# A change to a kernel

A Trainium2 kernel in raw Bass. Each change is traced through the code before it is run; then its result is given, and at the end why.

## The inputs

From the reference program:

~~~python
D_MODEL = 1024
BATCH = 1
SEQ = 512
DEPTH = 1
N_MEM = 256
XATTN_HEADS = 4
XATTN_HEAD_DIM = D_MODEL // XATTN_HEADS
D_FF = 2816
GLA_HEADS = 4
GLA_DK = 64
GLA_DV = 128
GLA_KEY_W = GLA_HEADS * GLA_DK
GLA_VAL_W = GLA_HEADS * GLA_DV
GATE_RANK = 16
GATE_TAU = 16.0
CHUNK = 64
CONV_W = 512
CONV_K = 3
D_MIX = GLA_VAL_W + CONV_W
EPS = 1e-6
IN_SPLITS = (GLA_KEY_W, GLA_KEY_W, GLA_VAL_W, GLA_VAL_W, GATE_RANK, GATE_RANK,
             CONV_W, CONV_W, CONV_W)
D_IN = sum(IN_SPLITS)
DEPTH_2 = 2
N_EVEN = (DEPTH_2 + 1) // 2
N_ODD = DEPTH_2 // 2
QBLK = 128
MASK_VALUE = -1e30
A_WIDTH = D_MODEL // 2
A_HEAD_DIM = 64
A_HEADS = A_WIDTH // (2 * A_HEAD_DIM)
B_WIDTH = D_MODEL - A_WIDTH
POOL_WINDOWS = (2, 4, 8, 16)
B_GROUPS = len(POOL_WINDOWS)
B_GROUP_DIM = B_WIDTH // B_GROUPS
AB_IN = 3 * A_WIDTH + B_WIDTH
C_HEAD_DIM = 64
C_Q_HEADS = D_MODEL // C_HEAD_DIM
C_KV_HEADS = 2
C_GROUP = C_Q_HEADS // C_KV_HEADS
C_WINDOW = 128
CONV_W_2 = 3
_drawn_inputs = setup_inputs
def setup_inputs(seed=0):
    out = dict(first_inputs(seed))
    for name, value in second_inputs(seed + 1).items():
        if name != "x":
            out[name + "_2"] = value
    return out
def setup_inputs(seed=0):
    import zlib
    import numpy as np
    out = dict(_drawn_inputs(seed))
    spreads = {}
    factors = {'ffn1_norm': 3.495,
     'gla_norm': 6.329,
     'conv_b': 4.015,
     'xattn_norm': 8.0,
     'mem_norm': 8.0,
     'ffn2_norm': 6.273,
     'a_q_norm_2': 5.639,
     'a_k_norm_2': 5.542,
     'a_lambda_2': 4.231,
     'a_sub_norm_2': 5.094,
     'c_norm_2': 8.0,
     'c_q_norm_2': 8.0,
     'c_k_norm_2': 8.0,
     'f_norm_2': 3.187,
     'f_conv_b_2': 3.303,
     'c_sinks_2': 51.675}
    for name, (base, spread) in spreads.items():
        noise = np.random.default_rng([zlib.crc32(name.encode()), seed]).standard_normal(out[name].shape)
        drawn = base * np.exp(spread * noise) if base else spread * noise
        out[name] = __import__('jax').numpy.asarray(drawn.astype(out[name].dtype))
    for name, factor in factors.items():
        out[name] = (out[name] * factor).astype(out[name].dtype)
    return out
~~~

## The kernel

This version passes the check below. Parts that the changes do not touch are left out, as marked.

~~~python
from contextlib import ExitStack
from math import exp as host_exp
import numpy as np
import concourse.bass as bass
from concourse import mybir
F32 = mybir.dt.float32
F32R = mybir.dt.float32r
I32 = mybir.dt.int32
ALU = mybir.AluOpType
ACT = mybir.ActivationFunctionType
AX = mybir.AxisListType
P = 128
T = 512
TB = T // P
D = 1024
DT = D // P
D_FF = 2816
FT = D_FF // P
M = 256
MB = M // P
EPS = 1e-6
HALF = P // 2
CHUNK = 64
NCHUNK = T // CHUNK
GLA_HEADS = 4
# ... lines 26 to 31 stand in the diff
RAW_SLOTS = 4
SPLIT_SLOTS = 4
AHEAD = 3
PAD = 16
FFN_UNITS = 2 * FT + DOWN_UNITS * DT
STAGES = [("ffn1", FFN_UNITS), ("mix", 33), ("xattn", 32), ("ffn2", FFN_UNITS), ("ab", 24),
          ("glu0", FFN_UNITS), ("swa", 18), ("glu1", FFN_UNITS)]
FIRST_UNIT = {}
UNITS = 0
for _name, _n in STAGES:
    FIRST_UNIT[_name] = UNITS
# ... lines 43 to 53 left out
def own(engine, instruction, sem, value):
    instruction.then_inc(sem, 1)
    engine.wait_ge(sem, value)
class Chip:
    def __init__(self, nc, ctx, units):
        self.nc, self.ctx, self.units, self.shared = nc, ctx, units, {}
        self.sb = lambda name, shape, dt=F32: ctx.enter_context(nc.sbuf_tensor(name, shape, dt))
        self.sem = lambda name: ctx.enter_context(nc.semaphore(name))
        self.psum = ctx.enter_context(nc.psum_tensor("psum", [P, 8, T], F32))
# ... lines 63 to 70 left out
        self.x_hi = self.sb("x_hi", [P, DT, T], F32R)
        self.x_lo = self.sb("x_lo", [P, DT, T], F32R)
        self.square = self.sb("square", [P, 2, T])
        self.square_sum = self.sb("square_sum", [P, T])
        self.root = self.sb("root", [P, T])
        self.rstd = self.sb("rstd", [P, T])
        self.root_col, self.rstd_col = self.sb("root_col", [P, 2 * TB]), self.sb("rstd_col", [P, 2 * TB])
# ... lines 78 to 80 left out
        self.row_d = self.sb("row_d", [P, T])
        self.columns = self.sb("columns", [P, N_COLUMNS])
        self.ident = self.sb("ident", [P, P])
# ... lines 84 to 89 stand in the diff
        self.x_landed = [self.sem(f"x_landed_{m}") for m in range(DT)]
        self.x_updated = self.sem("x_updated")
        self.x_hi_ready = self.sem("x_hi_ready")
        self.x_lo_ready = self.sem("x_lo_ready")
        self.x_squared = self.sem("x_squared")
        self.x_summed = self.sem("x_summed")
        self.stat_ready = self.sem("stat_ready")
# ... lines 97 to 102 stand in the diff
        return self.shared[name]
    def column(self, name, i=0, n=1):
        return self.columns[:, COLUMNS[name][0] + i:COLUMNS[name][0] + i + n]
    def bank(self, b):
        return self.psum[:, b, :]
    def load_program(self, sp, stream):
        dma = self.nc.sync.dma_start
        turns = self.units // RAW_SLOTS
        def load(u, slot):
            sp.wait_ge(self.w_lo_ready, u - (RAW_SLOTS - 1))
# ... lines 113 to 119 left out
    def split_hi(self, u, place):
# ... lines 121 to 126 left out
        act.activation(self.w_hi[:, place % SPLIT_SLOTS, :], self.w_raw[:, place % RAW_SLOTS, :],
                       ACT.Copy).then_inc(self.w_hi_ready, 1)
    def split_ahead(self, u, place):
        self.split_hi(u + AHEAD, place + AHEAD)
    def split_lo_program(self, pool):
        def lower(u, place):
            pool.wait_ge(self.w_hi_ready, u + 1)
            raw, split = place % RAW_SLOTS, place % SPLIT_SLOTS
            pool.tensor_tensor(self.w_lo[:, split, :], self.w_raw[:, raw, :],
                               self.w_hi[:, split, :].bitcast(F32), ALU.subtract).then_inc(self.w_lo_ready, 1)
# ... lines 137 to 142 left out
    def products(self, out, u, place, hi, lo, first=True, last=True, tiles=UNIT_TILES, k0=0, width=P,
# ... lines 144 to 148 left out
        for j in order:
            if x_needed is not None:
                pe.wait_ge(self.x_lo_ready, DT * x_needed + j + 1)
# ... lines 152 to 159 left out
    def token_products(self, outs, u, hi, lo, k_tiles, width, first, last):
# ... lines 161 to 164 left out
        for j, k in enumerate(k_tiles):
            for (b, c), out in outs.items():
                rows = slice(b * P, (b + 1) * P)
                at = j * width + c * step
# ... lines 169 to 174 left out
class Norm:
    def __init__(self, chip, n, gain, split_n, source, bank=4):
        self.c, self.n, self.gain, self.split_n, self.source, self.stat_bank = chip, n, gain, split_n, source, bank
    def done(self, m):
        return DT * self.n + m + 1
    def vector_update(self, m, factor=None, y=None, y_units=None):
        c, dve = self.c, self.c.nc.vector
        if y_units is not None:
            dve.wait_ge(c.units_done, y_units)
# ... lines 184 to 218 stand in the diff
        for b in range(TB):
            mm = pe.matmul(c.psum[:, self.stat_bank, 2 * b:2 * b + 2], c.square_sum[:, b * P:(b + 1) * P],
                           c.ones[:, 0:2], start=True, stop=True)
        mm.then_inc(c.stat_ready, 1)
    def scalar_root(self):
        c, act = self.c, self.c.nc.scalar
        act.wait_ge(c.stat_ready, self.n + 1)
        act.activation(c.root_col[:], c.psum[:, self.stat_bank, 0:2 * TB], ACT.Sqrt, scale=1.0 / D, bias=c.eps[:]
                       ).then_inc(c.root_ready, 1)
    def vector_rstd_col(self):
        c, dve = self.c, self.c.nc.vector
        dve.wait_ge(c.root_ready, self.n + 1)
        own(dve, dve.reciprocal(c.rstd_col[:], c.root_col[:]), c.rstd_col_ready, self.n + 1)
    def tensor_spread(self):
        c, pe = self.c, self.c.nc.tensor
        pe.wait_ge(c.rstd_col_ready, self.n + 1)
        for b in range(TB):
            mm = pe.transpose(c.psum[:, self.stat_bank, b * P:(b + 1) * P],
                              c.rstd_col[:, 2 * b:2 * b + 1].to_broadcast([P, P]), c.ident[:])
        mm.then_inc(c.rstd_spread, 1)
    def vector_rstd(self):
        c, dve = self.c, self.c.nc.vector
# ... lines 241 to 246 stand in the diff
        self.name, self.norm, self.next, self.scale, self.conv = name, norm, following, scale, conv
        self.u0 = FIRST_UNIT[name]
        with ExitStack() as scope:
            sb = lambda n, shape, dt=F32: scope.enter_context(c.nc.sbuf_tensor(f"{name}_{n}", shape, dt))
            self.h_hi = sb("hidden_hi", [P, FT, T], F32R)
            self.h_lo = sb("hidden_lo", [P, FT, T], F32R)
        self.done = FT * ["ffn1", "ffn2", "glu0", "glu1"].index(name)
        self.conv_done = 0 if conv is None else FT * conv
        sem = lambda n: c.shared_sem(f"ffn_{n}")
        self.gate_scaled, self.up_scaled = sem("gate_scaled"), sem("up_scaled")
        self.gate_mid, self.up_mid = sem("gate_mid"), sem("up_mid")
        self.gate_conv, self.up_conv = sem("gate_conv"), sem("up_conv")
        self.silu_ready = sem("silu_ready")
        self.hidden_ready = sem("hidden_ready")
        self.hidden_hi_ready, self.hidden_lo_ready = sem("hidden_hi_ready"), sem("hidden_lo_ready")
    def tensor(self, pe):
        c, u0 = self.c, self.u0
        def pair(i, peeled):
            for j in range(2):
                f = i * 2 + j
                for part in range(2):
                    if not peeled:
                        pe.wait_ge((self.gate_scaled, self.up_scaled)[part], f + (self.done - 1))
# ... lines 270 to 277 left out
        hidden = lambda k: pe.wait_ge(self.hidden_lo_ready, self.done + k + 1)
        d0 = u0 + 2 * FT
        group = SPLIT_SLOTS
        def down(i, peeled):
            for j in range(group):
                if not peeled:
                    pe.wait_ge(c.x_updated, i * group + (j + 1 + DT * self.next.n - group))
# ... lines 285 to 292 left out
    def scalar(self, act):
        c, u0 = self.c, self.u0
        def gated(f, place):
            c.split_ahead(f * 2 + u0, place)
            c.split_ahead(f * 2 + (u0 + 1), place + 1)
            if self.conv is None:
                act.wait_ge(self.gate_scaled, f + (self.done + 1))
                act.activation(c.row_c[:], c.row_c[:], ACT.Silu).then_inc(self.silu_ready, 1)
            else:
                for part, scaled, mid, row, out in ((0, self.gate_scaled, self.gate_mid, c.row_a, c.row_c),
                                                    (1, self.up_scaled, self.up_mid, c.row_b, c.row_d)):
                    if part == 1:
                        self.wait_if(act, self.hidden_hi_ready, f + self.done)
                    act.wait_ge(scaled, f + (self.done + 1))
                    act.activation(out[:], row[:, PAD:PAD + T], ACT.Identity,
                                   bias=self.table(f"f_conv_b{self.conv}", f, part * FT),
                                   scale=self.table(f"f_conv{self.conv}", f, (4 + part) * FT)).then_inc(mid, 1)
                act.wait_ge(self.gate_conv, f * 2 + (2 * self.conv_done + 2))
                act.activation(c.row_c[:], c.row_c[:], ACT.Silu).then_inc(self.silu_ready, 1)
            act.wait_ge(self.hidden_ready, f + (self.done + 1))
            act.activation(self.tile(self.h_hi, f), self.row3(c.row_d), ACT.Copy).then_inc(self.hidden_hi_ready, 1)
# ... lines 314 to 339 left out
    def vector(self, dve):
        c = self.c
        def gated(f, j):
# ... lines 343 to 347 left out
            dve.wait_ge(c.units_done, f * 2 + (self.u0 + 1))
            own(dve, dve.tensor_tensor(gate_row, gate_bank, c.rstd[:], ALU.mult), self.gate_scaled, f + (self.done + 1))
            dve.wait_ge(c.units_done, f * 2 + (self.u0 + 2))
            self.wait_if(dve, self.hidden_hi_ready, f + self.done)
# ... lines 352 to 361 left out
            dve.wait_ge(self.silu_ready, f + (self.done + 1))
# ... lines 363 to 376 left out
class Tally:
    def __init__(self, chip, name):
        self.sem, self.value = chip.sem(name), 0
    def own(self, engine, instruction):
        self.value += 1
        own(engine, instruction, self.sem, self.value)
class Out:
    def __init__(self, chip, u0, following, hi, lo, order, waits, banks=(4, 5, 6, 7)):
        self.c, self.u0, self.next, self.hi, self.lo = chip, u0, following, hi, lo
        self.order, self.waits, self.banks = order, waits, banks
# ... lines 387 to 406 left out
class Mix:
# ... lines 408 to 412 left out
    def __init__(self, chip, norm, following):
        c = self.c = chip
        self.norm, self.u0 = norm, FIRST_UNIT["mix"]
# ... lines 416 to 433 left out
        sem = lambda n: c.sem(f"mix_{n}")
# ... lines 435 to 462 left out
    def tensor(self, pe):
        c, norm = self.c, self.norm
# ... lines 465 to 472 left out
        def scores(s):
# ... lines 474 to 477 left out
            for hh in range(2):
                rows = slice(HALF * hh, HALF * hh + HALF)
                for b in range(TB):
                    at = slice(b * P, (b + 1) * P)
# ... lines 482 to 486 left out
            for b in range(TB):
                at = slice(b * P, (b + 1) * P)
# ... lines 489 to 505 left out
        def outputs(s):
# ... lines 507 to 511 left out
            for hh in range(2):
                rows = slice(HALF * hh, HALF * hh + HALF)
                head = 2 * p + hh
                for b in range(TB):
                    at = slice(b * P, (b + 1) * P)
                    pe.matmul(c.psum[:, 6 + hh, at], self.v[:, b, head * P:(head + 1) * P],
                              self.att[:, d, hh, at], start=d == 0 and b == 0, stop=False, skip_group_check=True)
                for n in range(1, NCHUNK) if d == 0 else range(NCHUNK - 1):
                    at = slice(n * CHUNK, (n + 1) * CHUNK)
# ... lines 521 to 583 left out
    def scalar(self, act):
        c, norm = self.c, self.norm
# ... lines 586 to 613 left out
        def squared(h):
# ... lines 615 to 618 left out
        def stat_root(h):
            act.wait_ge(self.stat_done, h + 1)
            act.activation(self.o_root[:, h, :], c.psum[:, 2 + h % 2, 0:2 * TB], ACT.Sqrt, scale=1.0 / P,
                           bias=c.eps[:]).then_inc(self.stat_root, 1)
# ... lines 623 to 635 left out
        for s in range(4):
# ... lines 637 to 642 left out
            act.activation(c.row_d[:], c.row_a[:, PAD:PAD + T], ACT.Identity, scale=c.column("conv_w", 4 + s),
                           bias=c.column("conv_b", s)).then_inc(self.conv_mid, 1)
# ... lines 645 to 671 left out
    def vector(self, dve):
        c, norm, chain = self.c, self.norm, self.vector_steps
# ... lines 674 to 736 left out
        def rstd(h):
# ... lines 738 to 810 left out
class Turns:
    def __init__(self, chip, name, turns):
        self.c, self.turns = chip, turns
        self.read = Tally(chip, f"{name}_turn_read")
    def index(self, turn):
        return self.turns.index(turn)
    def bank(self, turn):
        return self.c.bank(self.index(turn) % 2)
# ... lines 819 to 824 left out
class CrossAttention:
# ... lines 826 to 829 left out
    SCALE = 256 ** -0.5
    def __init__(self, chip, norm, following):
        c = self.c = chip
        self.norm, self.u0 = norm, FIRST_UNIT["xattn"]
        with ExitStack() as scope:
            sb = lambda n, shape, dt=F32: scope.enter_context(c.nc.sbuf_tensor(f"xattn_{n}", shape, dt))
            self.mixed_hi, self.mixed_lo = sb("mixed_hi", [P, DT, T], F32R), sb("mixed_lo", [P, DT, T], F32R)
            self.mem = sb("mem", [P, DT, M])
            self.mem_hi, self.mem_lo = sb("mem_hi", [P, DT, M], F32R), sb("mem_lo", [P, DT, M], F32R)
            self.k = sb("k", [P, DT, M])
            self.v = sb("v", [P, MB, D])
            self.q = sb("q", [P, 2, 2, T])
            self.p = sb("p", [P, TB, M])
            self.p_turned = sb("p_turned", [P, MB, T])
            self.mem_sum, self.mem_rstd = sb("mem_sum", [P, M]), sb("mem_rstd", [P, M])
            self.mem_col = sb("mem_col", [P, MB])
            self.most, self.bias, self.sums = sb("most", [P, TB]), sb("bias", [P, TB]), sb("sums", [P, TB])
            self.mem_squares = self.k
        sem = lambda n: c.sem(f"xattn_{n}")
        self.mem_landed, self.mem_hi_ready, self.mem_lo_ready = sem("mem_landed"), sem("mem_hi_ready"), sem("mem_lo_ready")
        self.mem_squared, self.mem_summed, self.mem_stat = sem("mem_squared"), sem("mem_summed"), sem("mem_stat")
        self.mem_root_ready, self.mem_rstd_ready = sem("mem_root_ready"), sem("mem_rstd_ready")
        self.mem_turned, self.mem_col_ready = sem("mem_turned"), sem("mem_col_ready")
        self.v_ready = sem("v_ready")
        self.scores_done, self.max_ready, self.exp_done = sem("scores_done"), sem("max_ready"), sem("exp_done")
        self.p_ready, self.p_turned_done = sem("p_ready"), sem("p_turned_done")
        self.copied_by_scalar, self.copied_by_vector = sem("copied_by_scalar"), sem("copied_by_vector")
        self.values_done = sem("values_done")
        self.mixed_hi_ready, self.mixed_lo_ready = sem("mixed_hi_ready"), sem("mixed_lo_ready")
        self.steps = Tally(c, "xattn_vector_steps")
        self.turns = Turns(c, "xattn", self.TURNS)
        self.out = Out(c, self.u0 + len(self.UNITS), following, self.mixed_hi, self.mixed_lo,
                       list(range(DT)), {k: (self.mixed_lo_ready, k + 1) for k in range(DT)})
# ... lines 863 to 866 left out
    def tensor(self, pe):
        c, norm, turns = self.c, self.norm, self.turns
# ... lines 869 to 891 left out
        def values(h):
# ... lines 893 to 896 left out
            for t in range(2):
                for j in range(MB):
                    at = (2 * h + t) * P
# ... lines 900 to 943 left out
    def scalar(self, act):
        c, norm = self.c, self.norm
        def ahead(name):
            c.split_ahead(self.unit(name), self.unit(name))
        def exps(h):
# ... lines 949 to 951 left out
            for b in range(TB):
                act.activation(self.p[:, b, :], c.psum[:, 2 + b // 2, (b % 2) * M:(b % 2 + 1) * M], ACT.Exp,
                               bias=self.bias[:, b:b + 1], scale=self.SCALE, accum_out=self.sums[:, b:b + 1]
# ... lines 955 to 999 left out
        c, norm, turns, chain = self.c, self.norm, self.turns, self.steps
# ... lines 1001 to 1080 left out
class DiffPool:
    HEADS = 4
    UNITS = ["k0", "q0", "v0", "v1", "v2", "v3", "k1", "q1", "u0", "k2", "q2", "u1", "k3", "q3", "u2", "u3"]
    EXTRAS = {0: ["k1", "q1"], 1: ["u0", "stats1"], 2: ["k2", "knorm1"], 3: ["q2"],
              4: ["pool0", "stats2"], 5: ["u1", "knorm2"], 6: ["k3", "ostat0"], 7: ["q3", "onorm0"],
# ... lines 1086 to 1094 stand in the diff
            self.v = sb("v", [P, TB, T])
            self.q, self.k = sb("q", [P, 2, T]), sb("k", [P, 2, T])
            self.bias = sb("bias", [P, self.HEADS, T + 3 * P])
# ... lines 1098 to 1112 left out
        sem = lambda n: c.sem(f"ab_{n}")
# ... lines 1114 to 1116 left out
        self.squared, self.stat_done, self.root_ready = sem("squared"), sem("stat_done"), sem("head_root_ready")
# ... lines 1118 to 1131 left out
    def loads(self, queue, bias, lam, pool_w, counts):
        for buffer, source in ((self.bias, bias), (self.lam_in, lam), (self.pool_w, pool_w), (self.counts, counts)):
            queue.dma_start(buffer[:], source).then_inc(self.consts, 16)
# ... lines 1135 to 1146 left out
    def tensor(self, pe):
        c, norm, turns = self.c, self.norm, self.turns
# ... lines 1149 to 1151 left out
        def stats(h):
            for m, name in enumerate((f"kstat{h}", f"qstat{h}")):
                pe.wait_ge(self.squared, 2 * h + m + 1)
# ... lines 1155 to 1196 left out
        def turn_att(n):
# ... lines 1198 to 1201 left out
            for b in range(i + 1):
                at = slice(b * P, (b + 1) * P)
                mm = pe.transpose(c.psum[:, 6, at], self.att[:, at], c.ident[:])
            mm.then_inc(self.att_turned_done, 1)
        def values(n):
            h, i = divmod(n, TB)
            pe.wait_ge(self.att_copied, n + 1)
            if i == 0 and h >= 1:
                pe.wait_ge(self.o_copied, h)
            for b in range(i + 1):
# ... lines 1212 to 1224 stand in the diff
                             [2 * n, 2 * n + 1], T, n == 0, n == 3)
            if n == 1:
# ... lines 1227 to 1232 stand in the diff
        for n in range(4 * TB):
            todo = self.extras(n)
            for kind, h in todo:
                if kind in ("k", "q", "u"):
                    project(f"{kind}{h}")
                elif kind != "stats":
                    {"pool": pool, "ostat": ostat, "knorm": knorm, "onorm": onorm}[kind](h)
# ... lines 1240 to 1252 left out
    def scalar(self, act):
        c, norm, turns = self.c, self.norm, self.turns
        def ahead(name):
            c.split_ahead(self.unit(name), self.unit(name))
        def square(h, n, buffer, name):
# ... lines 1258 to 1260 left out
            act.activation(c.square[:, n, :], buffer[:, h % 2, :], ACT.Square).then_inc(self.squared, 1)
        def roots(h):
# ... lines 1263 to 1265 left out
            act.activation(self.k_root[:], turns.bank(f"kstat{h}")[:, 0:2 * TB], ACT.Sqrt, scale=1.0 / HALF, bias=c.eps[:]
                           ).then_inc(self.root_ready, 1)
# ... lines 1268 to 1270 left out
            act.activation(self.q_root[:], turns.bank(f"qstat{h}")[:, 0:2 * TB], ACT.Sqrt, bias=self.eps64[:]
                           ).then_inc(self.root_ready, 1)
        def exps(n):
            act.wait_ge(self.max_ready, n + 1)
            keys = (n % TB + 1) * P
            for m in range(2):
                act.activation(self.s[:, n % 2, m, 0:keys], self.s[:, n % 2, m, 0:keys], ACT.Exp,
                               bias=self.negated[:, n % 2, m:m + 1], accum_out=self.sums[:, n % 2, m:m + 1]
                               ).then_inc(self.exp_done, 1)
        def copy_turned(n):
# ... lines 1281 to 1284 left out
            act.activation(self.att_turned[:].rearrange("p b q -> p (b q)")[:, 0:keys], c.psum[:, 6, 0:keys],
                           ACT.Copy).then_inc(self.att_copied, 1)
# ... lines 1287 to 1290 left out
        def ostat(h):
# ... lines 1292 to 1294 left out
            act.activation(self.o_root[:], turns.bank(f"ostat{h}")[:, 0:2 * TB], ACT.Sqrt, scale=1.0 / P,
                           bias=c.eps[:]).then_inc(self.o_root_ready, 1)
        def onorm(h):
            turns.wait_read(act, f"onorm{h}")
            act.activation(self.mixed_hi[:, h, :], self.o[:], ACT.Copy).then_inc(self.mixed_hi_ready, 1)
        def square_o(h):
            act.wait_ge(self.o_copied, h + 1)
# ... lines 1302 to 1310 stand in the diff
        act.wait_ge(self.lam_products, 1)
        act.activation(self.lam[:, 0:2], self.lam[:, 0:2], ACT.Exp).then_inc(self.lam_exp, 1)
        ahead("v0")
        square(0, 0, self.k, "k0")
        square(0, 1, self.q, "q0")
        ahead("v1")
        ahead("v2")
        act.wait_ge(c.rstd_ready, norm.n + 1)
# ... lines 1319 to 1344 left out
    def vector(self, dve):
        c, norm, turns, chain = self.c, self.norm, self.turns, self.steps
# ... lines 1347 to 1351 left out
        def stats(h):
            dve.wait_ge(self.root_ready, 2 * h + 1)
# ... lines 1354 to 1356 left out
            dve.wait_ge(self.root_ready, 2 * h + 2)
# ... lines 1358 to 1362 left out
        def u(g):
# ... lines 1364 to 1367 left out
            source, target = row_a, row_b
            for level in range(g + 1):
                chain.own(dve, dve.tensor_tensor(target(0), source(0), source(1 << level), ALU.add))
                source, target = target, source
# ... lines 1372 to 1392 left out
        def maxima(n):
# ... lines 1394 to 1397 left out
            for m in range(2):
                dve.wait_ge(self.scores_done, 2 * n + m + 1)
                dve.scalar_tensor_tensor(
                    self.s[:, n % 2, m, 0:keys], c.psum[:, 2 + n % 2 * 2 + m, 0:keys],
                    self.q_rstd[:, h % 2, 2 * i + m:2 * i + m + 1],
                    self.bias[:, h, (3 - i) * P:4 * P], ALU.mult, ALU.add).then_inc(self.scores_read, 1)
# ... lines 1404 to 1407 left out
        def attention(n):
# ... lines 1409 to 1415 left out
                dve.wait_ge(self.att_turned_done, n)
            own(dve, dve.scalar_tensor_tensor(self.att[:, 0:keys], p0, self.shares[:, 0:1], p1, ALU.mult, ALU.add),
                self.att_ready, n + 1)
# ... lines 1419 to 1428 stand in the diff
        chain.own(dve, dve.memset(self.eps64[:], HALF * EPS))
        dve.wait_ge(self.consts, 64)
        pairs = self.lam_in[:].rearrange("p (a b) f -> p a b f", b=2)
        chain.own(dve, dve.tensor_tensor(c.row_c[:, 0:P].rearrange("p (a f) -> p a f", a=2), pairs[:, :, 0, :],
                                         pairs[:, :, 1, :], ALU.mult))
        own(dve, dve.tensor_reduce(self.lam[:, 0:2], c.row_c[:, 0:P].rearrange("p (a f) -> p a f", a=2), AX.X,
                                   ALU.add), self.lam_products, 1)
        chain.own(dve, dve.tensor_tensor(self.qk_gain[:], c.column("a_q_norm"), c.column("a_k_norm"), ALU.mult))
        chain.own(dve, dve.tensor_scalar(self.sub_gain[:], c.column("a_sub_norm"), 1.0 - self.LAMBDA_INIT, None,
                                         ALU.mult))
        dve.wait_ge(self.lam_exp, 1)
        chain.own(dve, dve.tensor_scalar(self.lam[:, 2:3], self.lam[:, 1:2], self.lam[:, 0:1], self.LAMBDA_INIT,
# ... lines 1441 to 1446 stand in the diff
                self.v_ready, b + 1)
        maxima(0)
# ... lines 1449 to 1466 left out
class WindowAttention:
# ... lines 1468 to 1472 left out
    def __init__(self, chip, norm, following):
        c = self.c = chip
        self.norm, self.u0 = norm, FIRST_UNIT["swa"]
        turns = ["k", "q0", "q1", "kstat", "qstat0"]
        for n in range(4 * TB):
            turns += [f"{kind}{t}" for kind, t in self.extras(n) if kind == "q"]
            turns += [f"values{n - 2}"] if n >= 2 else []
            turns += [f"{kind}{g}" for kind, g in self.extras(n) if kind == "qstat"]
        turns += [f"values{4 * TB - 2}", f"values{4 * TB - 1}"]
        with ExitStack() as scope:
            sb = lambda n, shape, dt=F32: scope.enter_context(c.nc.sbuf_tensor(f"swa_{n}", shape, dt))
            self.mixed_hi, self.mixed_lo = sb("mixed_hi", [P, DT, T], F32R), sb("mixed_lo", [P, DT, T], F32R)
            self.k, self.v = sb("k", [P, T]), sb("v", [P, TB, P])
            self.q = sb("q", [P, 4, T])
            self.bias = sb("bias", [P, 16, 2 * P])
            self.s = sb("s", [P, 3, 4, 2 * P])
            self.p_turned = sb("p_turned", [P, 2, 4, 2, P])
            self.q_root, self.q_rstd = sb("q_root", [P, 2, 2 * TB]), sb("q_rstd", [P, DT, 2 * TB])
            self.most, self.negated = sb("most", [P, 4]), sb("negated", [P, 2, 4])
            self.sink, self.sums, self.shares = sb("sink", [P, 2, 4]), sb("sums", [P, 2, 4]), sb("shares", [P, 4])
            self.qk_gain, self.eps64 = sb("qk_gain", [P, 1]), sb("eps64", [P, 1])
        sem = lambda n: c.sem(f"swa_{n}")
        self.consts = sem("consts_landed")
        self.v_ready = sem("v_ready")
        self.squared, self.stat_done, self.root_ready = sem("squared"), sem("stat_done"), sem("head_root_ready")
        self.k_ready = sem("k_ready")
        self.scores_done, self.scores_read, self.max_ready = sem("scores_done"), sem("scores_read"), sem("max_ready")
        self.exp_done, self.p_ready, self.p_turned_done = sem("exp_done"), sem("p_ready"), sem("p_turned_done")
        self.copied_by_scalar, self.copied_by_vector = sem("copied_by_scalar"), sem("copied_by_vector")
        self.values_done, self.mixed_hi_ready = sem("values_done"), sem("mixed_hi_ready")
        self.steps = Tally(c, "swa_vector_steps")
        self.turns = Turns(c, "swa", turns)
        self.out = Out(c, self.u0 + len(self.UNITS), following, self.mixed_hi, self.mixed_lo,
                       list(range(DT)), {k: (self.turns.read.sem, turns.index(f"values{4 * (k // 2) + 3}") + 1)
                                         for k in range(DT)})
    def loads(self, queue, bias):
        queue.dma_start(self.bias[:], bias).then_inc(self.consts, 16)
# ... lines 1510 to 1515 left out
    def tensor(self, pe):
        c, norm, turns = self.c, self.norm, self.turns
# ... lines 1518 to 1520 left out
        def key_stat():
            pe.wait_ge(self.squared, 1)
            pe.matmul(turns.take(pe, "kstat"), c.block_ones[:], c.square[:, 0, :], start=True, stop=True
                      ).then_inc(self.stat_done, 1)
        def query_stats(g):
            bank = turns.take(pe, f"qstat{g}")
            for t in range(2 * g, 2 * g + 2):
                pe.wait_ge(self.squared, t + 2)
                for b in range(TB):
                    at = (t % 2 * TB + b) * 2
# ... lines 1531 to 1548 left out
        def turn_p(n):
# ... lines 1550 to 1554 left out
            for head in range(4):
                for b in range(len(blocks)):
                    at = (head % 2 * 2 + b) * P
# ... lines 1558 to 1601 left out
    def scalar(self, act):
        c, norm, turns = self.c, self.norm, self.turns
        def ahead(name):
            c.split_ahead(self.unit(name), self.unit(name))
        def square(n, source, name):
# ... lines 1607 to 1616 left out
        def exps(n):
            width = len(self.keys(n)[0]) * P
            act.wait_ge(self.max_ready, n + 1)
            for head in range(4):
                act.activation(self.s[:, n % 3, head, 0:width], self.s[:, n % 3, head, 0:width], ACT.Exp,
                               bias=self.negated[:, n % 2, head:head + 1],
# ... lines 1623 to 1646 left out
        act.activation(c.root[:], turns.bank("kstat"), ACT.Sqrt, scale=1.0 / HALF, bias=c.eps[:]
                       ).then_inc(self.root_ready, 1)
# ... lines 1649 to 1671 left out
    def vector(self, dve):
        c, norm, turns, chain = self.c, self.norm, self.turns, self.steps
# ... lines 1674 to 1676 left out
        def query_rstd(g):
            dve.wait_ge(self.root_ready, g + 2)
# ... lines 1679 to 1688 left out
        def maxima(n):
# ... lines 1690 to 1695 left out
            for head in range(4):
                t, half = divmod(head, 2)
                dve.scalar_tensor_tensor(
                    self.s[:, n % 3, head, 0:width], c.psum[:, 2 + n % 2 * 2 + half, t * 2 * P:t * 2 * P + width],
                    self.q_rstd[:, 2 * g + t, 2 * i + half:2 * i + half + 1],
                    self.bias[:, 4 * g + head, first:first + width], ALU.mult, ALU.add).then_inc(self.scores_read, 1)
# ... lines 1702 to 1725 left out
        def lower(n):
            g, i = divmod(n, TB)
            at = slice(i * P, (i + 1) * P)
# ... lines 1729 to 1743 left out
        dve.wait_ge(self.root_ready, 1)
# ... lines 1745 to 1761 left out
        self.out.vector(dve)
def block_program(nc, stream, x_in, columns, squares, masks, gate_w, mem, ab_bias, lam,
                  pool_w, counts, swa_bias, out, upto):
# ... lines 1765 to 1774 stand in the diff
        if "mix" in upto:
            mix = Mix(c, norms[1], norms[2])
            stages.append(mix)
        if "xattn" in upto:
            xattn = CrossAttention(c, norms[2], norms[3])
            stages.append(xattn)
# ... lines 1781 to 1794 stand in the diff
            for m in range(0, DT, 2):
                sp.dma_start(c.x[:, m, :], x_in[m]).then_inc(c.x_landed[m], 16)
            for u in range(RAW_SLOTS):
                sp.dma_start(c.w_raw[:, u, :], stream[u]).then_inc(c.w_landed[u], 16)
# ... lines 1799 to 1804 stand in the diff
        @block.scalar
        def _(act):
            act.dma_start(c.columns[:], columns).then_inc(c.columns_landed, 16)
# ... lines 1808 to 1814 left out
            for stage in stages:
# ... lines 1816 to 1818 left out
                    stage.loads(act, mem)
                if isinstance(stage, DiffPool):
                    stage.loads(act, ab_bias, lam, pool_w, counts)
# ... lines 1822 to 1837 stand in the diff
                norms[0].vector_split(m)
            for stage in stages:
                stage.vector(dve)
# ... lines 1841 to 1853 left out
    both = np.stack([feature_units(gate), feature_units(up)], 1).reshape(-1, P, UNIT)
    return [both, down_units(down)]
UPTO = tuple(name for name, _ in STAGES)
def pack(a):
# ... lines 1858 to 1868 left out
    conv = np.stack([features(cg), features(xv), features(bg)], 1).reshape(-1, P, UNIT)
# ... lines 1870 to 1937 left out
def kernel(**inputs):
    import numpy as _np
    import concourse.bacc as _bacc
# ... lines 1941 to 1947 stand in the diff
    r = _run(nc, [arrays], core_ids=[0])
    return r.results[0]["out"].reshape(D, T).T.reshape(1, T, D)
~~~

## The check

Each version is built for the chip and then run in the instruction-level simulator with its race detector on. The run must end, and the outputs must be finite and agree with the reference within bounds. A version can fail by a data race, a semaphore race, a deadlock, NaN or inf, wrong values, a read of memory that it has not written, or a refusal by the build. The simulator fills memory that was never written with NaN and refuses most reads of bytes that still belong to an earlier tile.

## Change 1, to the kernel above

~~~diff
--- before.py
+++ after.py
@@ -26,6 +26,7 @@
 GATE_TAU = 16.0
 GLA_DK = 64
 MASKED = 1e34
+STAGE_GAP = 32
 UNIT_TILES = 8
 UNIT = UNIT_TILES * P
 DOWN_UNITS = -(-FT // UNIT_TILES)
@@ -84,6 +85,11 @@
         self.ones = self.sb("ones", [P, P])
         self.block_ones = self.sb("block_ones", [P, P])
         self.eps = self.sb("eps", [P, 1])
+        self.eps_squared = self.sb("eps_squared", [P, 1])
+        self.stat_mix = self.sb("stat_mix", [P, 4 * TB])
+        self.final_root, self.final_rstd = self.sb("final_root", [P, 2 * TB]), self.sb("final_rstd", [P, 2 * TB])
+        self.final_gain = self.sb("final_gain", [P, DT])
+        self.spare = self.sb("spare", [P, STAGE_GAP])
         self.consts_landed = self.sem("consts_landed")
         self.out_landed, self.columns_landed = self.sem("out_landed"), self.sem("columns_landed")
         self.pads_zero = self.sem("pads_zero")
@@ -97,6 +103,11 @@
         self.root_ready = self.sem("root_ready")
         self.rstd_col_ready, self.rstd_spread = self.sem("rstd_col_ready"), self.sem("rstd_spread")
         self.rstd_ready = self.sem("rstd_ready")
+        self.gained_squared, self.gained_summed = self.sem("gained_squared"), self.sem("gained_summed")
+        self.final_gain_ready, self.stat_mixed = self.sem("final_gain_ready"), self.sem("stat_mixed")
+        self.final_root_ready, self.final_rstd_col_ready = self.sem("final_root_ready"), self.sem("final_rstd_col_ready")
+        self.final_spread, self.final_rstd_ready = self.sem("final_spread"), self.sem("final_rstd_ready")
+        self.x_normed = self.sem("x_normed")
     def shared_sem(self, name):
         if name not in self.shared:
             self.shared[name] = self.sem(name)
@@ -184,35 +195,34 @@
         if self.source == "add":
             own(dve, dve.scalar_tensor_tensor(c.x[:, m, :], y, factor, c.x[:, m, :], ALU.mult, ALU.add),
                 c.x_updated, self.done(m))
-        elif self.source == "final":
-            own(dve, dve.scalar_tensor_tensor(c.x[:, m, :], c.x[:, m, :], c.column("final_norm", m), c.rstd[:],
-                                              ALU.mult, ALU.mult), c.x_updated, self.done(m))
         else:
             dve.nop().then_inc(c.x_updated, 1)
+    def gain_column(self, m):
+        return self.c.column(self.gain, m)
     def vector_split(self, m):
         c, dve = self.c, self.c.nc.vector
         if self.gain:
             dve.wait_ge(c.x_hi_ready, self.hi_done(m))
-            dve.scalar_tensor_tensor(c.x_lo[:, m, :], c.x[:, m, :], c.column(self.gain, m),
+            dve.scalar_tensor_tensor(c.x_lo[:, m, :], c.x[:, m, :], self.gain_column(m),
                                      c.x_hi[:, m, :].bitcast(F32), ALU.mult, ALU.subtract
                                      ).then_inc(c.x_lo_ready, 1)
-        dve.wait_ge(c.x_squared, self.done(m))
-        if m == 0:
-            own(dve, dve.tensor_copy(c.square_sum[:], c.square[:, 0, :]), c.x_summed, self.done(m))
-        else:
-            own(dve, dve.tensor_tensor(c.square_sum[:], c.square_sum[:], c.square[:, m % 2, :], ALU.add),
-                c.x_summed, self.done(m))
+            dve.wait_ge(c.x_squared, self.done(m))
+            if m == 0:
+                own(dve, dve.tensor_copy(c.square_sum[:], c.square[:, 0, :]), c.x_summed, self.done(m))
+            else:
+                own(dve, dve.tensor_tensor(c.square_sum[:], c.square_sum[:], c.square[:, m % 2, :], ALU.add),
+                    c.x_summed, self.done(m))
     def hi_done(self, m):
         return DT * self.split_n + m + 1
     def scalar_tile(self, m):
         c, act = self.c, self.c.nc.scalar
         act.wait_ge(c.x_updated, self.done(m))
         if self.gain:
-            act.activation(c.x_hi[:, m, :], c.x[:, m, :], ACT.Copy, scale=c.column(self.gain, m)
+            act.activation(c.x_hi[:, m, :], c.x[:, m, :], ACT.Copy, scale=self.gain_column(m)
                            ).then_inc(c.x_hi_ready, 1)
-        if self.done(m) > 2:
-            act.wait_ge(c.x_summed, self.done(m) - 2)
-        act.activation(c.square[:, m % 2, :], c.x[:, m, :], ACT.Square).then_inc(c.x_squared, 1)
+            if self.done(m) > 2:
+                act.wait_ge(c.x_summed, self.done(m) - 2)
+            act.activation(c.square[:, m % 2, :], c.x[:, m, :], ACT.Square).then_inc(c.x_squared, 1)
     def tensor_stat(self):
         c, pe = self.c, self.c.nc.tensor
         pe.wait_ge(c.x_summed, self.done(DT - 1))
@@ -241,6 +251,78 @@
         self.vector_rstd_col()
         dve.wait_ge(c.rstd_spread, self.n + 1)
         own(dve, dve.tensor_copy(c.rstd[:], c.bank(self.stat_bank)), c.rstd_ready, self.n + 1)
+class FinalNorm(Norm):
+    def gain_column(self, m):
+        return self.c.final_gain[:, m:m + 1]
+    def vector_gain(self):
+        c, dve = self.c, self.c.nc.vector
+        own(dve, dve.tensor_tensor(c.final_gain[:], c.column("final_norm", 0, DT), c.column("ab_norm", 0, DT), ALU.mult),
+            c.final_gain_ready, 1)
+    def scalar_tile(self, m):
+        c, act = self.c, self.c.nc.scalar
+        if m == 0:
+            act.wait_ge(c.final_gain_ready, 1)
+        act.wait_ge(c.x_updated, self.done(m))
+        act.activation(c.x_hi[:, m, :], c.x[:, m, :], ACT.Copy, scale=self.gain_column(m)).then_inc(c.x_hi_ready, 1)
+        act.wait_ge(c.x_summed, self.done(m) - 1)
+        act.activation(c.square[:, 0, :], c.x[:, m, :], ACT.Square).then_inc(c.x_squared, 1)
+        if m > 0:
+            act.wait_ge(c.gained_summed, m)
+        act.activation(c.square[:, 1, :], c.x[:, m, :], ACT.Square, scale=c.column("final_norm", m)
+                       ).then_inc(c.gained_squared, 1)
+    def vector_split(self, m):
+        c, dve = self.c, self.c.nc.vector
+        dve.wait_ge(c.x_hi_ready, self.hi_done(m))
+        dve.scalar_tensor_tensor(c.x_lo[:, m, :], c.x[:, m, :], self.gain_column(m), c.x_hi[:, m, :].bitcast(F32),
+                                 ALU.mult, ALU.subtract).then_inc(c.x_lo_ready, 1)
+        for n, (squared, summed, total, done) in enumerate((
+                (c.x_squared, c.x_summed, c.square_sum, self.done(m)), (c.gained_squared, c.gained_summed, c.root, m + 1))):
+            dve.wait_ge(squared, done)
+            if m == 0:
+                own(dve, dve.tensor_copy(total[:], c.square[:, n, :]), summed, done)
+            else:
+                own(dve, dve.tensor_tensor(total[:], total[:], c.square[:, n, :], ALU.add), summed, done)
+    def tensor_stat(self):
+        c, pe = self.c, self.c.nc.tensor
+        pe.wait_ge(c.x_summed, self.done(DT - 1))
+        pe.wait_ge(c.gained_summed, DT)
+        for n, total in enumerate((c.square_sum, c.root)):
+            for b in range(TB):
+                at = 2 * (n * TB + b)
+                mm = pe.matmul(c.psum[:, self.stat_bank, at:at + 2], total[:, b * P:(b + 1) * P], c.ones[:, 0:2],
+                               start=True, stop=True)
+        mm.then_inc(c.stat_ready, 1)
+    def scalar_root(self):
+        c, act = self.c, self.c.nc.scalar
+        act.wait_ge(c.stat_mixed, 2)
+        act.activation(c.final_root[:], c.stat_mix[:, 0:2 * TB], ACT.Sqrt, scale=1.0 / D, bias=c.eps[:]
+                       ).then_inc(c.final_root_ready, 1)
+        act.activation(c.root_col[:], c.stat_mix[:, 2 * TB:4 * TB], ACT.Sqrt, scale=1.0 / D, bias=c.eps_squared[:]
+                       ).then_inc(c.root_ready, 1)
+    def vector_rstd_col(self):
+        c, dve = self.c, self.c.nc.vector
+        dve.wait_ge(c.stat_ready, self.n + 1)
+        own(dve, dve.tensor_copy(c.stat_mix[:], c.psum[:, self.stat_bank, 0:4 * TB]), c.stat_mixed, 1)
+        own(dve, dve.scalar_tensor_tensor(c.stat_mix[:, 2 * TB:4 * TB], c.stat_mix[:, 0:2 * TB], EPS,
+                                          c.stat_mix[:, 2 * TB:4 * TB], ALU.mult, ALU.add), c.stat_mixed, 2)
+        dve.wait_ge(c.final_root_ready, 1)
+        own(dve, dve.reciprocal(c.final_rstd[:], c.final_root[:]), c.final_rstd_col_ready, 1)
+        super().vector_rstd_col()
+    def tensor_final_spread(self, bank):
+        c, pe = self.c, self.c.nc.tensor
+        pe.wait_ge(c.final_rstd_col_ready, 1)
+        for b in range(TB):
+            mm = pe.transpose(bank[:, b * P:(b + 1) * P], c.final_rstd[:, 2 * b:2 * b + 1].to_broadcast([P, P]),
+                              c.ident[:])
+        mm.then_inc(c.final_spread, 1)
+    def vector_final(self, bank):
+        c, dve = self.c, self.c.nc.vector
+        dve.wait_ge(c.final_spread, 1)
+        own(dve, dve.tensor_copy(c.root[:], bank), c.final_rstd_ready, 1)
+        for m in range(DT):
+            dve.scalar_tensor_tensor(c.x[:, m, :], c.x[:, m, :], c.column("final_norm", m), c.root[:], ALU.mult, ALU.mult
+                                     ).then_inc(c.x_normed, 1)
+        dve.wait_ge(c.x_normed, DT)
 class Ffn:
     def __init__(self, chip, name, norm, following, scale, conv=None):
         c = self.c = chip
@@ -1086,9 +1168,9 @@
               8: ["pool1", "stats3"], 9: ["u2", "knorm3"], 10: ["ostat1"], 11: ["onorm1"],
               12: ["pool2"], 13: ["u3"], 14: ["ostat2"], 15: ["onorm2"]}
     LAMBDA_INIT = 0.8 - 0.6 * host_exp(-0.3 * 0)
-    def __init__(self, chip, norm_before, norm, following):
+    def __init__(self, chip, norm, following):
         c = self.c = chip
-        self.norm_before, self.norm, self.u0 = norm_before, norm, FIRST_UNIT["ab"]
+        self.norm, self.u0 = norm, FIRST_UNIT["ab"]
         with ExitStack() as scope:
             sb = lambda n, shape, dt=F32: scope.enter_context(c.nc.sbuf_tensor(f"ab_{n}", shape, dt))
             self.mixed_hi, self.mixed_lo = sb("mixed_hi", [P, DT, T], F32R), sb("mixed_lo", [P, DT, T], F32R)
@@ -1212,13 +1294,11 @@
                 mm = pe.matmul(c.psum[:, 7, i * P:(i + 1) * P], self.v[:, b, h * P:(h + 1) * P],
                                self.att_turned[:, b, :], start=b == 0, stop=b == i)
             mm.then_inc(self.values_done, 1)
-        self.norm_before.tensor_stat()
-        self.norm_before.tensor_spread()
         project("k0")
-        pe.wait_ge(c.rstd_ready, self.norm_before.n + 1)
         norm.tensor_stat()
         project("q0")
         norm.tensor_spread()
+        norm.tensor_final_spread(c.bank(3))
         pe.wait_ge(c.rstd_ready, norm.n + 1)
         for n in range(4):
             c.token_products({(b, 0): c.bank(4 + b) for b in range(TB)}, self.unit(f"v{n}"), c.x_hi, c.x_lo,
@@ -1227,6 +1307,7 @@
                 stats(0)
         knorm(0)
         pe.wait_ge(self.consts, 64)
+        pe.wait_ge(c.final_rstd_ready, 1)
         pe.wait_ge(self.v_ready, TB)
         scores(0)
         scores(1)
@@ -1302,9 +1383,6 @@
             if h >= 1:
                 act.wait_ge(self.o_stat, h)
             act.activation(self.o_square[:], self.o[:], ACT.Square).then_inc(self.o_squared, 1)
-        self.norm_before.scalar_root()
-        for m in range(DT):
-            norm.scalar_tile(m)
         ahead("k0")
         norm.scalar_root()
         ahead("q0")
@@ -1419,10 +1497,6 @@
         def copy_o(h):
             dve.wait_ge(self.values_done, TB * (h + 1))
             own(dve, dve.tensor_copy(self.o[:], c.bank(7)), self.o_copied, h + 1)
-        self.norm_before.vector_rstd()
-        for m in range(DT):
-            norm.vector_update(m)
-            norm.vector_split(m)
         norm.vector_rstd()
         take("k0", self.k[:, 0, :])
         take("q0", self.q[:, 0, :])
@@ -1441,6 +1515,7 @@
                                          ALU.subtract, ALU.subtract))
         stats(0)
         knorm(0)
+        norm.vector_final(c.bank(3))
         dve.wait_ge(c.units_done, self.unit("v3") + 1)
         for b in range(TB):
             own(dve, dve.tensor_scalar(self.v[:, b, :], c.bank(4 + b), c.rstd_col[:, 2 * b:2 * b + 1], None, ALU.mult),
@@ -1765,10 +1840,10 @@
     with ExitStack() as ctx:
         units = sum(n for name, n in STAGES if name in upto)
         c = Chip(nc, ctx, units)
-        norms = [Norm(c, n, gain, split_n, source) for n, (gain, split_n, source) in enumerate([
-            ("ffn1_norm", 0, "load"), ("mix_norm", 1, "add"), ("xattn_norm", 2, "add"), ("ffn2_norm", 3, "add"),
-            (None, None, "add"), ("ab_norm", 4, "final"), ("f0_norm", 5, "add"), ("c_norm", 6, "add"),
-            ("f1_norm", 7, "add"), (None, None, "add")])]
+        norms = [kind(c, n, gain, n, source) for n, (kind, gain, source) in enumerate([
+            (Norm, "ffn1_norm", "load"), (Norm, "mix_norm", "add"), (Norm, "xattn_norm", "add"),
+            (Norm, "ffn2_norm", "add"), (FinalNorm, "ab_norm", "add"), (Norm, "f0_norm", "add"), (Norm, "c_norm", "add"),
+            (Norm, "f1_norm", "add"), (Norm, None, "add")])]
         stages = []
         if "ffn1" in upto:
             stages.append(Ffn(c, "ffn1", norms[0], norms[1], 0.5))
@@ -1781,14 +1856,14 @@
         if "ffn2" in upto:
             stages.append(Ffn(c, "ffn2", norms[3], norms[4], 0.5))
         if "ab" in upto:
-            stages.append(DiffPool(c, norms[4], norms[5], norms[6]))
+            stages.append(DiffPool(c, norms[4], norms[5]))
         if "glu0" in upto:
-            stages.append(Ffn(c, "glu0", norms[6], norms[7], 1.0, conv=0))
+            stages.append(Ffn(c, "glu0", norms[5], norms[6], 1.0, conv=0))
         if "swa" in upto:
-            stages.append(WindowAttention(c, norms[7], norms[8]))
+            stages.append(WindowAttention(c, norms[6], norms[7]))
         if "glu1" in upto:
-            stages.append(Ffn(c, "glu1", norms[8], norms[9], 1.0, conv=1))
-        last_norm = norms[len(stages) + (len(stages) > 4)]
+            stages.append(Ffn(c, "glu1", norms[7], norms[8], 1.0, conv=1))
+        last_norm = norms[len(stages)]
         block = ctx.enter_context(nc.Block())
         @block.sync
         def _(sp):
@@ -1799,6 +1874,10 @@
             for n, t in enumerate((c.ident, c.ones, c.block_ones)):
                 sp.dma_start(t[:], squares[n]).then_inc(c.consts_landed, 16)
             c.load_program(sp, stream)
+            for m in range(DT):
+                sp.wait_ge(c.x_updated, last_norm.done(m))
+                sp.dma_start(out[m], c.x[:, m, :]).then_inc(c.out_landed, 16)
+            sp.wait_ge(c.out_landed, 16 * DT)
         @block.gpsimd
         def _(pool):
             c.split_lo_program(pool)
@@ -1822,16 +1901,14 @@
                 if isinstance(stage, WindowAttention):
                     stage.loads(act, swa_bias)
                 stage.scalar(act)
-            for m in range(DT):
-                act.wait_ge(c.x_updated, last_norm.done(m))
-                act.dma_start(out[m], c.x[:, m, :]).then_inc(c.out_landed, 16)
-            act.wait_ge(c.out_landed, 16 * DT)
         @block.vector
         def _(dve):
             for n, row in enumerate((c.row_a, c.row_b)):
                 own(dve, dve.memset(row[:], 0.0), c.pads_zero, n + 1)
             own(dve, dve.memset(c.eps[:], EPS), c.pads_zero, 3)
+            own(dve, dve.memset(c.eps_squared[:], EPS * EPS), c.pads_zero, 4)
             dve.wait_ge(c.columns_landed, 16)
+            norms[4].vector_gain()
             for m in range(DT):
                 dve.wait_ge(c.x_landed[m], 16)
                 norms[0].vector_update(m)
@@ -1941,7 +2018,7 @@
     from concourse import mybir as _mybir
     from concourse.bass_utils import run_bass_kernel_spmd as _run
     arrays = {"in_" + name: v for name, v in pack({k: _np.asarray(v) for k, v in inputs.items()}).items()}
-    nc = _bacc.Bacc("TRN2", target_bir_lowering=False, num_devices=1)
+    nc = _bacc.Bacc("TRN2", target_bir_lowering=False, num_devices=1, dynamic_dma_scratch_size=4096)
     args = [nc.dram_tensor(n, v.shape, _mybir.dt.float32, kind="ExternalInput").ap() for n, v in arrays.items()]
     args.append(nc.dram_tensor("out", (DT, P, T), _mybir.dt.float32, kind="ExternalOutput").ap())
     block_program(nc, *args, UPTO)
~~~

### Trace

1. Hunks in order.
 - Constants: `STAGE_GAP = 32`.
 - `Chip`: buffers `eps_squared`, `stat_mix` [P,16], `final_root`, `final_rstd` [P,8], `final_gain` [P,8], `spare` [P,32]; nine semaphores.
 - `Norm`: the "final" source goes, `gain_column` arrives, squares and sums move under `if self.gain`.
 - `FinalNorm`: two sums (`square_sum`, `c.root`), 16 stat columns in bank 4, mixed roots, a second spread, in-place scaling of `c.x`.
 - `DiffPool`: `norm_before` goes; `tensor_final_spread(c.bank(3))`, a PE wait on `final_rstd_ready`, `vector_final`.
 - `block_program`: nine norms instead of ten, `split_n = n`, `last_norm = norms[len(stages)]`, output DMAs moved to `sp`, `eps_squared` memset, `vector_gain`.
 - `kernel`: `dynamic_dma_scratch_size=4096`.

2. Space and semaphores. The growth is 4+64+32+32+32+128 = 292 bytes per partition before padding, and the scratch argument asks for 4096 bytes against the 16 KiB that the Trainium skill (SBUF) gives for SWDGE descriptors. The DMAs printed are issued from `sp` and `act`, which are HWDGE and have no SBUF ring. `spare` is never accessed. Nine semaphores are added to a set that, as far as printed, stays below the 256 on the core, of which some are reserved. No growth problem shows.

3. Is the algebra right? With S1 = sum x² and S2 = sum (x·g1)², the first norm gives x·g1/sqrt(S1/D+eps). Its second norm is x·g1·g2/sqrt(S2/D + eps·(S1/D+eps)). The code writes `stat_mix[8:16] = S1*EPS + S2`, then Sqrt with scale 1/D and bias EPS². That is (S2+eps·S1)/D + eps², the same expression. `final_root` uses S1/D+EPS and yields the residual scale. `final_gain` is g1·g2, used in both `x_hi` and `x_lo`. The values match.

4. Columns. `at = 2 * (n * TB + b)`: n=0 gives 0,2,4,6; n=1 gives 8,10,12,14, each two wide. All 16 columns are written, in one 2 KiB bank, each matmul with its own start and nothing accumulating later, so cleared bits cost nothing. `stat_mix[:, 0:4*TB]` copies exactly these.

5. Norm counters. FinalNorm has n=4: norms 0 to 3 leave `x_squared` and `x_summed` at 32. Tile 0 waits `done(0)-1` = 32, already reached; then it squares into slot 0 and brings `x_squared` to 33. Tile 3 waits 35 and `gained_summed` 3. Tile 7 waits 39 and 7, ending at 40 and 8. `stat_ready` reaches 5, `root_ready` 5, `rstd_col_ready` 5, `rstd_spread` 5. Norm 5 then runs on 41 to 48, with `split_n` 5 as before. The last norm, n=8, has no gain and now squares nothing; nobody waits on those sums. `x_updated` ends at 72 and `last_norm.done(7)` is 8·8+8 = 72.

6. Can norm 5 overwrite slot 0 too early? Its tile 0 waits `x_summed` 39, while norm 4's last slot-0 read is sum 40. Act has, however, passed `stat_mixed` 2 in `scalar_root`, which DVE posts only after all sums of norm 4 completed. The question closes there.

7. Is there a cycle between Act and DVE per tile? DVE tile m: update x, await `x_hi_ready`, write `x_lo`, await `x_squared`, sum, await `gained_squared`, sum. Act tile m: await `x_updated`, write `x_hi`, await the sum of m-1, square, await the gained sum of m-1, square. Each wait looks to the same tile's earlier step or the previous tile. No cycle. The ffn2 loop that calls these is in left-out lines; the calls are by method, so the subclass is reached.

8. First accesses. `final_gain` is written after `columns_landed` and Act waits `final_gain_ready` 1. `eps_squared` is memset with an own wait (`pads_zero` 4) before anything DVE posts later, and Act reads it after `stat_mixed` 2. `c.root` is first copied for m=0, then summed; PE reads it after `gained_summed` 8. `final_rstd` comes after `final_root_ready`. The spread reads it after `final_rstd_col_ready`. All written first.

9. `c.root` reuse. `vector_final` overwrites it after `final_spread`; PE's reading matmuls precede in order and signalled `stat_ready`, which DVE awaited. The copy has an own wait before the eight multiplies. The printed later writer, the swa Sqrt, comes after `x_normed` and the whole of ab's output stage.

10. In-place `c.x`. Act reads of x for `x_hi`, the plain square and the gained square are covered by `x_hi_ready`, `x_squared` and `gained_squared`, all awaited by DVE. The closing `dve.wait_ge(c.x_normed, DT)` precedes any later residual addition. The residual then sees the normalised x, as before.

11. Bank 3. PE writes it after `tensor_spread`; DVE copies it in `vector_final`. The next bank-3 writer is `scores(0)`, whose destinations, by the printed reader, are `2 + n % 2 * 2 + m`, so 2 and 3. The new `pe.wait_ge(c.final_rstd_ready, 1)` stands before it. In between PE writes v into 4 to 7 and turns into 0 and 1. A bank × quadrant collision would be an error by the Trainium skill (PSUM), but none overlaps. Earlier users of bank 3 in ffn2 are drained because `tensor_stat` waited `x_summed` 40.

12. Removed block. `project("k0")` formerly followed a `tensor_stat` that waited for every tile; now it is first. Could it write bank 0 while DVE still reads an ffn2 bank? The down banks are in left-out lines. Gate and up results are consumed before `hidden_lo_ready`, and `stat_bank` 4 with `Out` banks 4 to 7 suggests residual outputs above 3. Nothing printed shows a conflict. Buffers of ab that may reuse ffn2 memory are written by Act and DVE after the last `x_updated`, hence after the last down unit.

13. Deadlock in ab. DVE: `vector_rstd` needs stat (after k0) and spread (after q0). Act does `ahead("k0")`, root, `ahead("q0")`; weights for k0 and q0 were split three ahead. `final_spread` is posted before v0, so DVE's wait after `knorm(0)` is met, and PE's wait on `final_rstd_ready` follows. Then v is read by DVE and `v_ready` reaches 4. No cycle.

14. Output on `sp`: the loop waits 65 to 72 after all weight loads, reads x after own-completed updates, and waits `out_landed` 128. Act no longer increments it, so the count is exact.

15. Forecast: counters, algebra and orders hold. The riskiest new access is the bank-3 spread, closed by `pe.wait_ge(c.final_rstd_ready, 1)`. The residual doubt is the unseen ffn2 down banks against the earlier `project("k0")`. A pass is expected.

Verdict before the run: it passes the check (chance of passing: 84 in 100).

### Result

The version passed the check. It also gave the right result on a Trainium2 chip.

## Why change 1 passed

A near version failed with a data race:

~~~text
PsumBankConflict: PSUM bank conflict (core 0): Activation READ(psum) and the earlier DVE READ(psum) both use PSUM bank 4, partitions 0-31, and nothing orders them: the earlier instruction is DVE instruction #517 and engine Activation is only synchronized with DVE instructions through #516.
Prior Instruction I-3271 : DVE TensorCopy wait:S[stat_ready]>=5 out=[dt.float32@stat_mix_set:[[8, 128], [1, 8]]] in=[dt.float32@psum_set+2056:[[4096, 128], [1, 8]]]  update:S[stat_mixed]++1
[cut]
~~~

From that version to this one:

~~~diff
--- before.py
+++ after.py
@@ -27,5 +27,5 @@
 GLA_DK = 64
 MASKED = 1e34
-STAGE_GAP = 40
+STAGE_GAP = 32
 UNIT_TILES = 8
 UNIT = UNIT_TILES * P
@@ -87,5 +87,5 @@
         self.eps = self.sb("eps", [P, 1])
         self.eps_squared = self.sb("eps_squared", [P, 1])
-        self.stat_mix = self.sb("stat_mix", [P, 2 * TB])
+        self.stat_mix = self.sb("stat_mix", [P, 4 * TB])
         self.final_root, self.final_rstd = self.sb("final_root", [P, 2 * TB]), self.sb("final_rstd", [P, 2 * TB])
         self.final_gain = self.sb("final_gain", [P, DT])
@@ -295,16 +295,15 @@
     def scalar_root(self):
         c, act = self.c, self.c.nc.scalar
-        act.wait_ge(c.stat_ready, self.n + 1)
-        act.activation(c.final_root[:], c.psum[:, self.stat_bank, 0:2 * TB], ACT.Sqrt, scale=1.0 / D, bias=c.eps[:]
+        act.wait_ge(c.stat_mixed, 2)
+        act.activation(c.final_root[:], c.stat_mix[:, 0:2 * TB], ACT.Sqrt, scale=1.0 / D, bias=c.eps[:]
                        ).then_inc(c.final_root_ready, 1)
-        act.wait_ge(c.stat_mixed, 2)
-        act.activation(c.root_col[:], c.stat_mix[:], ACT.Sqrt, scale=1.0 / D, bias=c.eps_squared[:]
+        act.activation(c.root_col[:], c.stat_mix[:, 2 * TB:4 * TB], ACT.Sqrt, scale=1.0 / D, bias=c.eps_squared[:]
                        ).then_inc(c.root_ready, 1)
     def vector_rstd_col(self):
         c, dve = self.c, self.c.nc.vector
         dve.wait_ge(c.stat_ready, self.n + 1)
-        own(dve, dve.tensor_copy(c.stat_mix[:], c.psum[:, self.stat_bank, 2 * TB:4 * TB]), c.stat_mixed, 1)
-        own(dve, dve.scalar_tensor_tensor(c.stat_mix[:], c.psum[:, self.stat_bank, 0:2 * TB], EPS, c.stat_mix[:],
-                                          ALU.mult, ALU.add), c.stat_mixed, 2)
+        own(dve, dve.tensor_copy(c.stat_mix[:], c.psum[:, self.stat_bank, 0:4 * TB]), c.stat_mixed, 1)
+        own(dve, dve.scalar_tensor_tensor(c.stat_mix[:, 2 * TB:4 * TB], c.stat_mix[:, 0:2 * TB], EPS,
+                                          c.stat_mix[:, 2 * TB:4 * TB], ALU.mult, ALU.add), c.stat_mixed, 2)
         dve.wait_ge(c.final_root_ready, 1)
         own(dve, dve.reciprocal(c.final_rstd[:], c.final_root[:]), c.final_rstd_col_ready, 1)
~~~

The easiest break is statistics bank 4. The sixteen columns of sums that PE leaves there are needed by two engines: DVE mixes them, and Act takes two square roots. In this version only DVE reads the bank: `tensor_copy(c.stat_mix[:], c.psum[:, self.stat_bank, 0:4 * TB])`. Act starts with `act.wait_ge(c.stat_mixed, 2)`, and both Sqrts read `c.stat_mix` in SBUF. PE next writes bank 4 in `tensor_spread`, after `rstd_col_ready`, which DVE posts after its copy.

In the near version Act waited only for `stat_ready` and read columns `0:2 * TB` of the bank, while DVE, released by the same `stat_ready`, copied columns `2 * TB:4 * TB`. The message names that copy, `in=[dt.float32@psum_set+2056`, against an Activation read of bank 4, partitions 0-31. Both are reads and their columns are disjoint. The Trainium skill's PSUM page counts a bank × quadrant, reads against reads included, and reports such pairs raising `PSUM_COLLISION` on the chip. The near version's later DVE read of columns `0:2 * TB` likely conflicted too; the message names only the copy.

The plain `Norm.scalar_root` also reads the bank from Act. There DVE waits for `root_ready` first, so the two engines never read it unordered.

The trace in hindsight. The forecast was right, but the deciding point was only partly argued. Step 4 recorded that `stat_mix` copies all 16 columns, and steps 6 and 8 cited Act's wait for `stat_mixed` 2, yet for square-slot reuse and first writes. No step asked whether Act and DVE read bank 4 together; step 15 named bank 3 the riskiest access instead. Step 12 passes over the DMA writes of `DiffPool.loads`, which go out on Act's queue. The recounts agree: 292 bytes, 33 to 40 for norm 4, 72 for the last `x_updated`. Steps 7 and 12 rested partly on left-out ffn2 lines. For this program the pass settles step 12's doubt about the earlier `project("k0")`, and the chip's right result agrees.

To carry over. When a change lets a second engine use matmul statistics, list every ScalarE and VectorE access to that PSUM bank and quadrant, reads and disjoint columns included, and find the wait that orders each pair across engines.
